# A change to a kernel

A Trainium2 kernel in Tile for eight cores. Each change is traced through the code before it is run; then its result is given, and at the end why.

## The inputs

From the reference program:

~~~python
D_MODEL = 1024
BATCH = 1
SEQ = 256
DEPTH = 2
GRID_W = 64
CTX_LEN = 256
D_FF = 2816
H_RET = 4
RET_DV = D_MODEL // H_RET
RET_DK = RET_DV // 2
RET_CHUNK = 128
H_DIFF = 8
DIFF_DV = D_MODEL // H_DIFF
DIFF_DH = DIFF_DV // 2
Q_BLOCK = 128
ROPE_BASE = 10000.0
RET_DECAY_EXP0 = 5.0
EPS = 1e-6
N_MOD = 9
SPLIT_SIZES = (H_RET * RET_DK, H_RET * RET_DK, H_RET * RET_DV, H_RET * RET_DV,
               H_DIFF * 2 * DIFF_DH, H_DIFF * 2 * DIFF_DH, H_DIFF * DIFF_DV, 2 * D_MODEL)
SPLIT_POINTS = tuple(int(v) for v in np.cumsum(SPLIT_SIZES)[:-1])
IN_WIDTH = int(sum(SPLIT_SIZES))
kernel_name = "hybrid_retention_diffattn_dit_block"
_drawn_inputs = setup_float32
def setup_float32(seed: int = 0) -> dict:
    key = jax.random.key(0)
    ks = jax.random.split(key, 15)
    f32 = jnp.float32
    nrm = lambda k, shape, s: s * jax.random.normal(k, shape, f32)
    decay0 = jnp.log(2.0 ** (RET_DECAY_EXP0 + jnp.arange(H_RET, dtype=f32)) - 1.0)
    return {
        "x": nrm(ks[0], (BATCH, SEQ, D_MODEL), 1.0),
        "c": nrm(ks[1], (BATCH, D_MODEL), 1.0),
        "ctx": nrm(ks[2], (BATCH, CTX_LEN, D_MODEL), 1.0),
        "c_ctx": nrm(ks[3], (D_MODEL,), 1.0),
        "w_ada": nrm(ks[4], (DEPTH, D_MODEL, N_MOD * D_MODEL), D_MODEL ** -0.5),
        "b_ada": nrm(ks[5], (DEPTH, N_MOD * D_MODEL), 0.02),
        "norm_w": 1.0 + nrm(ks[6], (DEPTH, 6, D_MODEL), 0.02),
        "ffn_w_in": nrm(ks[7], (DEPTH, 2, D_MODEL, 2 * D_FF), D_MODEL ** -0.5),
        "ffn_w_out": nrm(ks[8], (DEPTH, 2, D_FF, D_MODEL), D_FF ** -0.5),
        "w_in": nrm(ks[9], (DEPTH, D_MODEL, IN_WIDTH), D_MODEL ** -0.5),
        "w_out": nrm(ks[10], (DEPTH, D_MODEL, D_MODEL), D_MODEL ** -0.5),
        "ret_decay_logit": decay0[None, None, :] + nrm(ks[11], (DEPTH, 2, H_RET), 0.1),
        "ret_gn_w": 1.0 + nrm(ks[12], (DEPTH, H_RET * RET_DV), 0.02),
        "diff_lambda": nrm(ks[13], (DEPTH, 4, DIFF_DH), 0.1),
        "diff_subln_w": 1.0 + nrm(ks[14], (DEPTH, DIFF_DV), 0.02),
    }
def setup_float32(seed=0):
    import zlib
    import numpy as np
    out = dict(_drawn_inputs(seed))
    spreads = {}
    factors = {'ret_gn_w': 5.383, 'diff_lambda': 3.055, 'diff_subln_w': 4.861}
    for name, (base, spread) in spreads.items():
        noise = np.random.default_rng([zlib.crc32(name.encode()), seed]).standard_normal(out[name].shape)
        drawn = base * np.exp(spread * noise) if base else spread * noise
        out[name] = jnp.asarray(drawn.astype(out[name].dtype))
    for name, factor in factors.items():
        out[name] = (out[name] * factor).astype(out[name].dtype)
    return out
def setup_inputs():
    return {k: jnp.asarray(v).astype(jnp.bfloat16) for k, v in setup_float32(0).items()}
~~~

## The kernel

This version passes the check below.

~~~python
import bisect
import contextlib
import math
import numpy as np
import ml_dtypes
import concourse.bass as bass
from concourse import mybir
BF = mybir.dt.bfloat16
F32 = mybir.dt.float32
I32 = mybir.dt.int32
ACT = mybir.ActivationFunctionType
OP = mybir.AluOpType
AX = mybir.AxisListType
G8 = [list(range(8))]
EPS = 1e-6
RC2, RCA, RCB = 0.37551552, -3.3344152, 4.9974213
MAGIC = float(0x5F3759DF)
D = 1024
NCT = 8
T = 256
DFF = 2816
FT = (0, 128, 224)
AX8 = ("core_a", "core_b", "hbm")
def input_shard_spec():
    return {
        "x": (None, AX8, None),
        "ctx": (None, AX8, None),
        "c": (None, AX8),
        "c_ctx": (AX8,),
        "w_ada": (None, AX8, None),
        "ffn_w_out": (None, None, AX8, None),
        "w_out": (None, AX8, None),
    }
NTAB = 1024 + 512
NID = 704
def _pos():
    i = np.arange(128)
    return np.stack([(i // 16) * 32 + t * 16 + i % 16 for t in range(2)])
def _const_table():
    tab = np.zeros((128, NTAB), np.float64)
    p = np.arange(128)
    for t in range(2):
        pos = _pos()[t]
        ang = pos[None, :] * (10000.0 ** (-(p % 64) / 64.0))[:, None]
        rc = (p // 32) % 2
        pos2 = np.where(rc[:, None] == 0, pos[None, :] // 64, pos[None, :] % 64)
        ang2 = pos2 * (10000.0 ** (-(p % 16) / 16.0))[:, None]
        for k, a in enumerate((ang, ang2)):
            tab[:, t * 256 + k * 128:t * 256 + (k + 1) * 128] = np.cos(a)
            tab[:, 512 + t * 256 + k * 128:512 + t * 256 + (k + 1) * 128] = np.sin(a)
        for st in range(2):
            tab[:, 1024 + t * 256 + st * 128:1024 + t * 256 + (st + 1) * 128] = pos[None, :] - _pos()[st][:, None]
    return tab.astype(ml_dtypes.bfloat16)
def _ident_table():
    tab = np.zeros((128, NID), np.float64)
    tab[:, 0:128] = np.eye(128)
    tab[:, 128:256] = 1.0 / D
    tab[:, 512:576] = 1.0
    hi = float(np.float64(EPS).astype(ml_dtypes.bfloat16))
    tab[0, 384:512], tab[1, 384:512] = hi, EPS - hi
    for m in range(128):
        first = (m // 16) % 2 == 0
        tab[m + 16 if first else m - 16, 256 + m] = -1.0 if first else 1.0
        tab[(m + 64) % 128, 576 + m] = -1.0 if m < 64 else 1.0
    return tab.astype(ml_dtypes.bfloat16)
class _Nm:
    def __init__(self, name):
        self.name = name
class _PAP:
    def __init__(self, vt, ap, chain):
        self.vt, self.real, self.chain = vt, ap, chain
        self.tensor = _Nm(vt)
    def _do(self, m, a, k):
        return _PAP(self.vt, getattr(self.real, m)(*a, **k), self.chain + ((m, a, k),))
    def __getitem__(self, idx):
        return self._do("__getitem__", (idx,), {})
    def __getattr__(self, m):
        if m in ("rearrange", "unsqueeze", "broadcast_to", "bitcast"):
            return lambda *a, **k: self._do(m, a, k)
        return getattr(self.real, m)
    def on(self, base):
        for m, a, k in self.chain:
            base = getattr(base, m)(*a, **k)
        return base
class _Eng:
    def __init__(self, rec, real, name):
        self._r, self._e, self._n = rec, real, name
    def __getattr__(self, m):
        f = getattr(self._e, m)
        return lambda *a, **k: self._r.add(self._n, f, m, a, k)
def _is_ap(x):
    return hasattr(x, "tensor") and hasattr(x, "shape")
def _n(x):
    return int(np.prod(list(x.shape)[1:])) if len(x.shape) > 1 else 1
def _psum(x):
    return x.space == bass.MemoryType.PSUM
def _region(a):
    if isinstance(a, _PAP):
        return 0, 128, 1
    ps, pn = a.ap[0]
    ps = max(ps, 1)
    p0, off = divmod(a.offset, ps)
    m = 1
    for st, n in sorted(a.ap[1:]):
        if st == 0 or n == 1:
            continue
        if m == (1 << st) - 1 or (st == 1 and m == 1):
            m = (1 << (st * n)) - 1
        else:
            m = sum(m << (st * i) for i in range(n))
    return p0, p0 + pn, m << off
def _hit(a, b):
    return a[0] < b[1] and b[0] < a[1] and (a[2] & b[2]) != 0
class _Rec:
    LAT = {"PE": 200, "DVE": 150, "ACT": 155, "POOL": 0, "SP": 0, "GP": 200}
    def __init__(self):
        self.ops, self.hist, self.slots, self.first, self.gone = [], {}, {}, {}, set()
        self.prio, self.nvt, self.uses, self.banks = 1, 0, {}, []
    def tile(self, pool, bufs, shape, dt, tag=None, name=None):
        t = pool.tile(shape, dt, tag=tag or name, name=name)
        key = (id(pool), tag or name)
        seq = self.slots.setdefault(key, [])
        nm = t[:].tensor.name
        if len(seq) >= bufs:
            self.first[nm] = seq[-bufs]
        seq.append(nm)
        return t
    def psum(self, shape, dt=F32):
        nm = f"vb{self.nvt}"
        self.nvt += 1
        n = int(np.prod(shape[1:]))
        ap = _PAP(nm, self.banks[0][:], ())
        if dt == BF:
            ap = ap.bitcast(BF)
        ap = ap[0:shape[0], 0:n]
        if len(shape) == 3:
            ap = ap.rearrange("p (a b) -> p a b", a=shape[1])
        self.uses[nm] = 0
        return ap
    def add(self, eng, f, m, args, kw, reads=None, writes=None, dur=None, done=None, dma=0, lead=0):
        if reads is None:
            out = kw.get("out", args[0] if args else None)
            writes = [out] + ([kw["accum_out"]] if kw.get("accum_out") is not None else [])
            rest = list(args[(0 if "out" in kw else 1):]) + [v for k, v in kw.items() if k not in ("out", "accum_out")]
            reads = [a for a in rest if _is_ap(a)]
        if dur is None:
            dur = self.cost(eng, m, writes[0], reads, kw)
        i = len(self.ops)
        deps = set()
        vts = {a.tensor.name for a in list(reads) + list(writes) if isinstance(a, _PAP)}
        for v in vts:
            self.uses[v] += 1
        sp = eng == "SP"
        regs = [(a.tensor.name, _region(a)) for a in reads], [(a.tensor.name, _region(a)) for a in writes]
        for nm, r in regs[0]:
            assert nm not in self.gone, nm
            deps.update(j for j, w, q in self.hist.get(nm, ()) if w and _hit(r, q))
        for nm, r in regs[1]:
            h = self.hist.get(nm)
            if nm in self.first:
                self.gone.add(self.first[nm])
            if nm in self.first:
                deps.update(j for j, _, _ in self.hist.get(self.first[nm], ()))
            deps.update(j for j, _, q in (h or ()) if _hit(r, q) or (eng == "PE" and self.ops[j]["e"] == "PE"))
        for nm, r in regs[0]:
            self.hist.setdefault(nm, []).append((i, False, r))
        for nm, r in regs[1]:
            self.hist.setdefault(nm, []).append((i, True, r))
        self.ops.append(dict(vts=vts, pr=(self.prio, i), e=eng, f=f, m=m, a=args, k=kw, d=dur, done=done if done is not None else dur, deps=deps, dma=dma, lead=lead,
                             n=max(1, _n(kw["rhs"]) if "rhs" in kw else int(reads[0].shape[0]) if eng == "PE" else 1),
                             rows=int(reads[0].shape[0]) if eng == "PE" else 0,
                             w=writes[0].tensor.name))
        return i
    @staticmethod
    def cost(eng, m, out, reads, kw):
        n = _n(out)
        if eng == "PE":
            n = _n(kw["rhs"]) if "rhs" in kw else int(reads[0].shape[0])
            return max(n, 32) / 1.95
        n = max([n] + [_n(r) for r in reads])
        if eng == "ACT":
            return 51 + n / 1.2 + (0 if _psum(reads[0]) else 43) + (186 if kw.get("accum_out") is not None else 0)
        if eng == "DVE":
            sb = not any(_psum(r) for r in reads if _n(r) > 1) and not _psum(out)
            two = sb and all(mybir.dt.size(r.dtype) == 2 for r in reads + [out] if _n(r) > 1)
            if m in ("tensor_mul", "tensor_add", "tensor_sub", "tensor_tensor"):
                n = n / 2 if two else n
            elif m in ("tensor_scalar", "tensor_copy"):
                n = n / 4 if two else (n / 2 if sb else n)
            elif m == "reciprocal":
                n = 8 * n
            return 69 + n / 0.96
        return 300
    def emit(self, tc):
        ops = self.ops
        n = len(ops)
        succ = [[] for _ in range(n)]
        for i, o in enumerate(ops):
            for j in o["deps"]:
                succ[j].append(i)
        left = [len(o["deps"]) for o in ops]
        fin = [0.0] * n
        base = [300.0] * n
        free = dict.fromkeys(self.LAT, 300.0)
        dma = 0.0
        TICK, OFF, ENTRY = 8192 / 2.4, 8500.0, 3060
        cols = {}
        def clock(t):
            k = int((t + OFF) // TICK)
            if cols.get(k - 1, 0) < ENTRY:
                return 1.2
            return 2.4 if cols.get(k - 2, 0) < ENTRY else 1.95
        where, uses, last = {}, dict(self.uses), {}
        pset = {int(v[2:]) for o in ops if o["pr"][0] > 0 for v in o["vts"]}
        pend = sorted(pset)
        avail = {b: 0.0 for b in range(len(self.banks))}
        sp_next = [i for i, o in enumerate(ops) if o["e"] == "SP"]
        spp = 0
        ready = {i for i in range(n) if left[i] == 0}
        order = []
        while ready:
            m, cand = 1e18, []
            for i in ready:
                o = ops[i]
                if o["e"] == "SP" and i != sp_next[spp]:
                    continue
                est = max(free[o["e"]], base[i])
                new = [v for v in o["vts"] if v not in where]
                if new:
                    if o["pr"][0] > 0:
                        v = int(new[0][2:])
                        if len(avail) <= 1 + min(3, bisect.bisect_left(pend, v)):
                            continue
                    elif not avail:
                        continue
                    est = max(est, min(avail.values()))
                if "paced" in o:
                    est = max(est, dma - o["lead"] - 300)
                m = min(m, est)
                cand.append((est, i))
            est, i = min((c for c in cand if c[0] <= m + 30), key=lambda c: ops[c[1]]["pr"])
            o = ops[i]
            e = o["e"]
            for v in o["vts"]:
                if v not in where:
                    where[v] = min(avail, key=lambda q: avail[q])
                    del avail[where[v]]
                    if int(v[2:]) in pset:
                        pend.remove(int(v[2:]))
            if e == "PE":
                o["d"] = o["done"] = max(o["n"] / clock(est) + 2, 16 if clock(est) > 2 else 27)
                k = int((est + OFF) // TICK)
                cols[k] = cols.get(k, 0) + o["n"] * o["rows"] / 128
            if o["dma"]:
                st = max(est + o["lead"], dma + (750 if o.get("comm") == "rs" else 0))
                dma = st + o["dma"]
                fin[i] = max(est + o["done"], dma + (900 if e == "SP" else 250))
            else:
                fin[i] = est + o["done"]
            free[e] = est + o["d"]
            for v in o["vts"]:
                uses[v] -= 1
                last[v] = max(last.get(v, 0), fin[i] + self.LAT[e])
                if uses[v] == 0:
                    avail[where[v]] = last[v]
            if e == "SP":
                spp += 1
            o["t"] = est
            order.append(i)
            ready.discard(i)
            for j in succ[i]:
                p = ops[j]
                same = p["e"] == e
                lat = 0 if same and e in ("PE", "POOL", "SP") and not o["dma"] else self.LAT[e]
                base[j] = max(base[j], fin[i] + lat)
                left[j] -= 1
                if left[j] == 0:
                    ready.add(j)
        assert len(order) == n
        order.sort(key=lambda i: ops[i]["t"])
        done = sorted((fin[i], i) for i in order if ops[i]["e"] in ("PE", "DVE", "ACT"))
        for i in order:
            if "paced" in ops[i]:
                k = bisect.bisect_left(done, (ops[i]["t"], 0)) - 1
                if k >= 0 and done[k][0] > ops[i]["t"] - 2500:
                    ops[i]["gate"] = done[k][1]
        where_at = {i: k for k, i in enumerate(order)}
        groups = []
        for i in order:
            if "comm" in ops[i]:
                free_by = [j for j in ops[i]["deps"] if ops[j]["w"] != ops[i]["src"].tensor.name]
                if (ops[i]["comm"] == "ag" and groups and len(groups[-1]) < 3
                        and all(where_at[j] < where_at[groups[-1][0]] for j in free_by)):
                    groups[-1].append(i)
                else:
                    groups.append([i])
        head = {g[0]: (n, g) for n, g in enumerate(groups)}
        stack, cc, slot = contextlib.ExitStack(), None, {}
        def sub(x):
            return x.on(self.banks[where[x.vt]][:]) if isinstance(x, _PAP) else x
        for i in order:
            o = ops[i]
            if "comm" not in o:
                o["ins"] = o["f"](*[sub(x) for x in o["a"]], **{k: sub(v) for k, v in o["k"].items()})
                continue
            if i in head:
                stack.close()
                gn, g = head[i]
                cc = stack.enter_context(tc.collective(
                    replica_groups=G8, sems=len(g), stream=f"g{gn % 4}", shared_outs=[ops[j]["dst"] for j in g],
                    shared_ins=[ops[j]["src"] for j in g if ops[j]["comm"] == "rs"]))
                slot = dict(zip(g, cc.sems))
            rs = o["comm"] == "rs"
            kw = dict(reduce=o["pat"], op=OP.add) if rs else dict(repeat=o["pat"])
            inc = cc.remote_dma_broadcast_einops(o["dst"], o["src"], remote_sem=slot[i], **kw)
            cc.wait_inc(slot[i], inc, acquire=[o["dst"]], acquire_for_writing=[o["src"]] if rs else [])
        stack.close()
        return max(fin)
def kernel(tc, ins, outs):
    nc = tc.nc
    R = _Rec()
    V, S, PE = _Eng(R, nc.vector, "DVE"), _Eng(R, nc.scalar, "ACT"), _Eng(R, nc.tensor, "PE")
    GP = _Eng(R, nc.gpsimd, "POOL")
    with contextlib.ExitStack() as es:
        BUFS = {"wp": 1, "cp": 1, "ap": 2, "qp": 1, "mp": 1, "sp": 1}
        pools = {n: es.enter_context(tc.tile_pool(name=n, bufs=b)) for n, b in BUFS.items()}
        pp = es.enter_context(tc.tile_pool(name="ps", bufs=1, space=bass.MemoryType.PSUM))
        R.banks = [pp.tile([128, 512], F32, name=f"bank{i}") for i in range(8)]
        class _Pool:
            def __init__(self, n):
                self.n = n
            def tile(self, shape, dt, tag=None, name=None):
                return R.tile(pools[self.n], BUFS[self.n], shape, dt, tag=tag, name=name)
        wp, cp, ap, qp, mp, sp = (_Pool(n) for n in ("wp", "cp", "ap", "qp", "mp", "sp"))
        psum = R.psum
        def nbytes(x):
            return int(np.prod(list(x.shape))) * mybir.dt.size(x.dtype)
        idd = nc.inline_tensor(_ident_table(), name="identtab")
        tabd = nc.inline_tensor(_const_table(), name="consttab")
        idt = cp.tile([128, NID], BF, name="idt")
        tab = cp.tile([128, NTAB], BF, name="tab")
        xin = cp.tile([32, 2, D], BF, name="xin")
        cin = cp.tile([128, 2], BF, name="cin")
        adaA = wp.tile([128, 2048], BF, name="adaA")
        rows = cp.tile([96, 3, 128], BF, name="rows")
        def early(q, out, in_):
            R.add("SP", lambda: q.dma_start(out=out, in_=in_), "dma", (), {}, reads=[], writes=[out],
                  dur=200, done=1900, dma=max(100, nbytes(out) / 330), lead=1000)
        A, Q = nc.scalar, nc.sync
        early(Q, cin[:, 0:1], ins["c"].rearrange("o k -> k o"))
        early(A, cin[:, 1:2], ins["c_ctx"][:].unsqueeze(1))
        early(Q, adaA[:, 0:1024], ins["w_ada"][0][:, 0:1024])
        early(A, adaA[:, 1024:2048], ins["w_ada"][0][:, 1024:2048])
        early(Q, xin[:, 1, :], ins["ctx"][0])
        early(Q, idt[:], idd[:, :])
        early(Q, xin[:, 0, :], ins["x"][0])
        early(Q, rows[:, 0, :], ins["norm_w"].rearrange("l n (c p) -> (l n c) p", p=128))
        early(Q, rows[0:72, 1:3, :], ins["b_ada"].rearrange("l (j p) -> j l p", p=128))
        pid = nc.sync.partition_id()
        ident, onesd, rotm, rotr = idt[:, 0:128], idt[:, 128:256], idt[:, 256:384], idt[:, 576:704]
        epsr, one2 = idt[0:2, 384:512], idt[0:2, 512:544]
        adas, wins, wouts, mixw, mixo = {}, {}, {}, {}, {}
        def load(out, in_, eff=1.0):
            def emit():
                i = nc.sync.dma_start(out=out, in_=in_)
                g = R.ops[k].get("gate")
                if g is not None:
                    tc.add_manual_dep(i.ins, R.ops[g]["ins"].ins.name,
                                      mybir.DependencyInfo(mybir.DependencyClass.Sync, mybir.DependencyReason.DATA),
                                      reason="pace")
                return i
            k = R.add("SP", emit, "dma", (), {}, reads=[], writes=[out], dur=450, done=2100,
                      dma=max(100, eff * nbytes(out) / 330), lead=1030)
            R.ops[k]["paced"] = True
        def load_ada(l):
            t = wp.tile([128, 9216], BF, tag="ada", name=f"ada{l}")
            lo = 2048 if l == 0 else 0
            n = (9216 - lo) // 1024
            for i in range(n):
                a = lo + i * 1024
                load(t[:, a:a + 1024], ins["w_ada"][l][:, a:a + 1024])
            adas[l] = t
        def load_ffn_in(l, i):
            t = wp.tile([128, 8, 704], BF, tag=f"fi{(2 * l + i) % 3}", name=f"fi{l}{i}")
            src = ins["ffn_w_in"][l, i].rearrange("(k p) c -> p k c", p=128)
            for k in range(0, 8, 4):
                for h in range(2):
                    load(t[:, k:k + 4, h * 352:(h + 1) * 352],
                         src[:, k:k + 4, bass.ds(pid * 352 + h * DFF, 352)])
            wins[l, i] = t
        def load_ffn_out(l, i):
            t = wp.tile([128, 3, D], BF, tag=f"fo{(2 * l + i) % 3}", name=f"fo{l}{i}")
            src = ins["ffn_w_out"][l, i]
            load(t[:, 0:2, :], src[0:256, :].rearrange("(k p) c -> p k c", p=128))
            load(t[32:128, 2, :], src[256:352, :])
            V.memset(t[0:32, 2, :], 0.0)
            wouts[l, i] = t
        hd = pid // 2
        odd = pid % 2
        def load_mix(l):
            t = wp.tile([128, 8, 1280], BF, tag="mw", name=f"mw{l}")
            src = ins["w_in"][l].rearrange("(k p) c -> p k c", p=128)
            offs = [hd * 128, hd * 128 + 512, pid * 128 + 3072, pid * 128 + 4096,
                    pid * 128 + 1024, None, pid * 128 + 5120, pid * 128 + 2048,
                    pid * 128 + 6144, pid * 128 + 7168]
            offs[5] = hd * 256 + (1 - odd) * 128 + 1024
            for j in [0, 1, 2, 3, 4, 5, 6, 7, 8, 9]:
                for k in (0, 4):
                    load(t[:, k:k + 4, j * 128:(j + 1) * 128], src[:, k:k + 4, bass.ds(offs[j], 128)], 2.0)
            mixw[l] = t
            o = wp.tile([128, D], BF, name=f"mo{l}")
            load(o[:], ins["w_out"][l])
            mixo[l] = o
        load_ffn_in(0, 0)
        load_ffn_out(0, 0)
        load_ada(0)
        dl = cp.tile([128, 2, 2], BF, name="dl")
        lamv = cp.tile([128, 2, 4, 64], BF, name="lamv")
        wg = cp.tile([128, 2, 2, 128], BF, name="wg")
        for l in range(2):
            load(dl[:, l, :], ins["ret_decay_logit"][l][:, bass.ds(hd, 1)]
                 .rearrange("a b -> b a").partition_broadcast(128))
            load(lamv[:, l, :, :], ins["diff_lambda"][l].unsqueeze(0).partition_broadcast(128))
            load(wg[:, l, 0, :], ins["ret_gn_w"][l:l + 1, bass.ds(pid * 128, 128)].partition_broadcast(128))
            load(wg[:, l, 1, :], ins["diff_subln_w"][l:l + 1, :].partition_broadcast(128))
        load(tab[:], tabd[:, :])
        load_mix(0)
        load_ffn_in(0, 1)
        load_ffn_out(0, 1)
        cos4 = tab[:, 0:512].rearrange("p (t k q) -> p t k q", t=2, k=2)
        sin4 = tab[:, 512:1024].rearrange("p (t k q) -> p t k q", t=2, k=2)
        def tr(in_, pp, ff):
            t = psum([ff, pp], BF)
            PE.transpose(t[:], in_, ident[0:pp, 0:pp])
            return t
        th0 = cp.tile([128, 2], F32, name="th0")
        S.activation(th0[:], cin[:], ACT.Tanh, scale=0.5)
        sc = cp.tile([128, 2], F32, name="sc")
        V.scalar_tensor_tensor(sc[:], th0[:], 1.0, cin[:], op0=OP.add, op1=OP.mult)
        scb = cp.tile([128, 2], BF, name="scb")
        V.tensor_scalar(scb[:], sc[:], 0.5, None, op0=OP.mult)
        nwT = cp.tile([128, 2, 6, 8], F32, name="nwT")
        pt = tr(rows[0:96, 0, :], 96, 128)
        V.tensor_copy(nwT[:].rearrange("p l n c -> p (l n c)"), pt[:])
        baT = cp.tile([128, 2, 72], F32, name="baT")
        for l in range(2):
            pt = tr(rows[0:72, 1 + l, :], 72, 128)
            V.tensor_copy(baT[:, l, :], pt[:])
        mod = {}
        for l in range(2):
            mod[l] = cp.tile([128, 72, 2], F32, name=f"mod{l}")
        def ada(l, lo, hi, wt):
            n = hi - lo
            ps = psum([128, n, 2])
            for j in range(n):
                PE.matmul(ps[:, j, :], lhsT=wt[:, (lo + j) * 128:(lo + j + 1) * 128], rhs=scb[:],
                          start=True, stop=True)
            part = qp.tile([128, n, 2], F32, tag="adp", name="adp")
            S.copy(part[:], ps[:])
            allp = qp.tile([128, 8, n, 2], F32, tag="adall", name="adall")
            gather(allp[:], part[:], "R p j s -> S p R j s")
            V.tensor_reduce(mod[l][:, lo:hi, :], allp[:].rearrange("p r j s -> p j s r"), axis=AX.X, op=OP.add)
            V.tensor_tensor(mod[l][:, lo:hi, :], mod[l][:, lo:hi, :],
                            baT[:, l, lo:hi].unsqueeze(2).broadcast_to([128, n, 2]), op=OP.add)
        def comm(kind, dst, src, pat, **model):
            k = R.add("POOL", None, kind, (), {}, reads=[src], writes=[dst], **model)
            R.ops[k].update(comm=kind, dst=dst, src=src, pat=pat)
        def gather(dst, src, pat):
            comm("ag", dst, src, pat, dur=100, done=1370 + nbytes(dst) / 360, lead=400, dma=max(300, nbytes(dst) / 360))
        def scatter(dst, src):
            comm("rs", dst, src, "R p S f -> S p f", dur=800, done=1390 + nbytes(src) / 180, lead=1170, dma=nbytes(src) / 180)
        coef = {}
        BC = [128, 8, 16]
        def coef_ab(l, b, streams=(1, 0)):
            tmp = sp.tile([128, 8, 2], F32, tag="ctmp", name="ctmp")
            m = mod[l]
            V.scalar_tensor_tensor(tmp[:], m[:, (3 * b + 1) * 8:(3 * b + 2) * 8, :], 1.0,
                                   nwT[:, l, 2 * b, :].unsqueeze(2).broadcast_to([128, 8, 2]), op0=OP.add, op1=OP.mult)
            for s in streams:
                A = ap.tile(BC, BF, tag=f"coA{s}", name="co")
                S.mul(A[:], tmp[:, :, s].unsqueeze(2).broadcast_to(BC), RC2)
                B = ap.tile(BC, BF, tag=f"coB{s}", name="co")
                S.copy(B[:], m[:, 24 * b:24 * b + 8, s].unsqueeze(2).broadcast_to(BC))
                coef["A", l, b, s], coef["B", l, b, s] = A, B
        def coef_g(l, b, streams=(1, 0)):
            tmp = sp.tile([128, 8, 2], F32, tag="ctmp", name="ctmp")
            V.scalar_tensor_tensor(tmp[:], mod[l][:, (3 * b + 2) * 8:(3 * b + 3) * 8, :], (RC2 if b == 1 else 0.5 * RC2),
                                   nwT[:, l, 2 * b + 1, :].unsqueeze(2).broadcast_to([128, 8, 2]),
                                   op0=OP.mult, op1=OP.mult)
            for s in streams:
                Gt = ap.tile(BC, BF, tag=f"coG{s}", name="co")
                S.copy(Gt[:], tmp[:, :, s].unsqueeze(2).broadcast_to(BC))
                coef["G", l, b, s] = Gt
        xres = {}
        def load_res(s):
            pt = psum([128, 8, 32], BF)
            for c in range(8):
                PE.transpose(pt[:, c, :], xin[:, s, c * 128:(c + 1) * 128], ident[0:32, 0:32])
            for t in range(2):
                xt = cp.tile(BC, F32, name=f"xr{s}{t}")
                V.tensor_copy(xt[:], pt[:, :, t * 16:(t + 1) * 16])
                xres[s, t] = xt
        def rsq(v, n, tag, dt):
            y0 = sp.tile([128, n], F32, tag=f"ny{tag}", name="ny")
            V.tensor_scalar(y0[:].bitcast(I32), v.bitcast(I32), -0.5, MAGIC, op0=OP.mult, op1=OP.add)
            a = sp.tile([128, n], F32, tag=f"na{tag}", name="na")
            V.tensor_mul(a[:], y0[:], y0[:])
            w = sp.tile([128, n], F32, tag=f"nw{tag}", name="nw")
            V.tensor_mul(w[:], a[:], v)
            p = sp.tile([128, n], F32, tag=f"np{tag}", name="np")
            V.scalar_tensor_tensor(p[:], w[:], RCA, w[:], op0=OP.add, op1=OP.mult)
            r = sp.tile([128, n], dt, tag=f"nr{tag}", name="nr")
            V.scalar_tensor_tensor(r[:], p[:], RCB, y0[:], op0=OP.add, op1=OP.mult)
            return r
        def rstd_of(src, h):
            sq = sp.tile(BC, BF, tag=f"sq{h}", name="sq")
            S.activation(sq[:], src, ACT.Square)
            v = psum([128, 16])
            for c in range(8):
                PE.matmul(v[:], lhsT=onesd, rhs=sq[:, c, :], start=(c == 0), stop=False)
            PE.matmul(v[:], lhsT=epsr, rhs=one2[:, 0:16], start=False, stop=True)
            return rsq(v[:], 16, h, BF)[:].unsqueeze(1).broadcast_to(BC)
        def post(l, b, h, y):
            z = sp.tile(BC, BF, tag=f"z{h}", name="z")
            V.tensor_mul(z[:], y, coef["G", l, b, h[0]][:])
            r = rstd_of(y, h)
            u = sp.tile(BC, BF, tag=f"u{h}", name="u")
            V.tensor_mul(u[:], z[:], r)
            xt = xres[h]
            V.tensor_add(xt[:], xt[:], u[:])
        def pre(l, b, h):
            xt = xres[h]
            r = rstd_of(xt[:], h)
            xa = sp.tile(BC, BF, tag=f"xa{h}", name="xa")
            V.tensor_mul(xa[:], xt[:], coef["A", l, b, h[0]][:])
            h1 = sp.tile(BC, BF, tag=f"h1{h}", name="h1")
            V.tensor_mul(h1[:], xa[:], r)
            hh = sp.tile(BC, BF, tag=f"h{h}", name="h")
            V.tensor_add(hh[:], h1[:], coef["B", l, b, h[0]][:])
            hT = qp.tile([128, 8, 8, 16], BF, tag=f"hT{h}", name="hT")
            gather(hT[:], hh[:], "R p c t -> S p R c t")
            return hT
        def out_proj(h, nk, wt, rhs, scale):
            src = qp.tile([128, 8, 8, 16], BF, tag=f"src{h}", name="src")
            for cc in range(2):
                ps = psum([128, 4, 128])
                for c2 in range(4):
                    for i in range(nk):
                        PE.matmul(ps[:, c2, :], lhsT=wt(i, cc * 4 + c2), rhs=rhs(i), start=(i == 0), stop=(i == nk - 1))
                S.mul(src[:, :, cc * 4:cc * 4 + 4, :].rearrange("p r c t -> p c r t"),
                      ps[:].rearrange("p c (r t) -> p c r t", t=16), scale)
            y = ap.tile(BC, BF, tag=f"y{h}", name="y")
            scatter(y[:].rearrange("p c t -> p (c t)"), src[:].rearrange("p r c t -> p r (c t)"))
            return y[:]
        def ffn(l, i, h, hT):
            w, wo = wins[l, i], wouts[l, i]
            hid = sp.tile([128, 3, 128], BF, tag=f"hid{h}", name="hid")
            ps = [psum([128, 3, 128]), psum([128, 3, 128])]
            for half in range(2):
                for j, f0 in enumerate(FT):
                    for k in range(8):
                        PE.matmul(ps[half][:, j, :], lhsT=w[:, k, half * 352 + f0:half * 352 + f0 + 128],
                                  rhs=hT[:, :, k, :], start=(k == 0), stop=(k == 7))
            th = sp.tile([128, 3, 128], BF, tag=f"th{h[0]}", name="th")
            S.activation(th[:], ps[0][:], ACT.Tanh, scale=0.5)
            u = sp.tile([128, 3, 128], BF, tag=f"hu{h[0]}", name="hu")
            V.scalar_tensor_tensor(u[:], th[:], 1.0, ps[0][:], op0=OP.add, op1=OP.mult)
            V.tensor_mul(hid[:], u[:], ps[1][:])
            return out_proj(h, 3, lambda i2, c: wo[:, i2, c * 128:(c + 1) * 128], lambda i2: hid[:, i2, :], 0.5)
        P_, kv, hCs, Us, Ps = {}, {}, {}, {}, {}
        def proj(l, h, hT, full):
            s, t = h
            w = mixw[l]
            hC = qp.tile([128, 8, 128], BF, tag=f"hC{h}", name="hC")
            V.tensor_copy(hC[:].rearrange("p c (r t) -> p c r t", t=16), hT[:].rearrange("p r c t -> p c r t"))
            hCs[h] = hC
            if t == 0:
                kv[s] = (qp.tile([128, 4, 2, 128], BF, tag=f"qk{s}", name="qk"),
                         qp.tile([128, 2, 384], BF, tag=f"v{s}", name="vt"))
            qk, vt = kv[s]
            kinds = (0, 1, 2, 3) if full else (1, 3)
            ps = psum([128, len(kinds), 128])
            for n, c in enumerate(kinds):
                for k in range(8):
                    PE.matmul(ps[:, n, :], lhsT=w[:, k, c * 128:(c + 1) * 128], rhs=hC[:, k, :],
                              start=(k == 0), stop=(k == 7))
            if s == 0:
                raw = mp.tile([128, 4, 128], BF, tag="raw", name="raw")
                S.copy(raw[:], ps[:])
                pr = psum([128, 4, 128])
                PE.matmul(pr[:, 0:2, :], lhsT=rotr, rhs=raw[:, 0:2, :], start=True, stop=True)
                PE.matmul(pr[:, 2:4, :], lhsT=rotm, rhs=raw[:, 2:4, :], start=True, stop=True)
                t1 = mp.tile([128, 4, 128], BF, tag="t1", name="t1")
                t2 = mp.tile([128, 4, 128], BF, tag="t2", name="t2")
                B4 = [128, 2, 2, 128]
                def v4(x):
                    return x.rearrange("p (a b) q -> p a b q", a=2)
                V.tensor_mul(v4(t1[:]), v4(raw[:]), cos4[:, t].unsqueeze(2).broadcast_to(B4))
                V.tensor_mul(v4(t2[:]), v4(pr[:]), sin4[:, t].unsqueeze(2).broadcast_to(B4))
                V.tensor_add(qk[:, :, t, :], t1[:], t2[:])
            elif full:
                S.copy(qk[:, :, t, :], ps[:])
            else:
                S.copy(qk[:, 1::2, t, :], ps[:])
            pv = psum([128, 384])
            for k in range(8):
                PE.matmul(pv[:], lhsT=hC[:, k, :], rhs=w[:, k, 512:896], start=(k == 0), stop=(k == 7))
            S.copy(vt[:, t, :], pv[:])
        def gates(l, h):
            w, hC = mixw[l], hCs[h]
            pg = psum([128, 384])
            for k in range(8):
                PE.matmul(pg[:], lhsT=hC[:, k, :], rhs=w[:, k, 896:1280], start=(k == 0), stop=(k == 7))
            U = mp.tile([128, 2, 128], BF, tag=f"U{h}", name="U")
            th = mp.tile([128, 384], BF, tag=f"gth{h}", name="gth")
            S.activation(th[:], pg[:], ACT.Tanh, scale=0.5)
            u1 = mp.tile([128, 128], BF, tag=f"gu{h}", name="gu")
            V.scalar_tensor_tensor(u1[:], th[:, 0:128], 1.0, pg[:, 0:128], op0=OP.add, op1=OP.mult)
            u2 = mp.tile([128, 128], BF, tag=f"gu2{h}", name="gu2")
            V.scalar_tensor_tensor(u2[:], th[:, 128:256], 1.0, u1[:], op0=OP.add, op1=OP.mult)
            V.tensor_mul(U[:, 0, :], u2[:], P_["wgs"][:, l, 0, :])
            V.scalar_tensor_tensor(U[:, 1, :], th[:, 256:384], 1.0, P_["wgs"][:, l, 1, :], op0=OP.add, op1=OP.mult)
            Us[h] = U
        def scores(l, h):
            s, t = h
            src = [1, 0] if s == 0 else [1]
            ns = len(src)
            qk = kv[s][0]
            Z = sp.tile([128, 2], F32, tag=f"Z{h}", name="Z")
            Ps[h] = [Z]
            for c in range(2):
                ps = psum([128, ns * 256])
                for g, q in enumerate(src):
                    PE.matmul(ps[:, g * 256:(g + 1) * 256], lhsT=qk[64 * c:64 * c + 64, 2, t, :],
                              rhs=kv[q][0][64 * c:64 * c + 64, 3, :, :], start=True, stop=True)
                nm = sp.tile([128, 1], F32, tag=f"nm{h}{c}", name="nm")
                V.reduce_max(nm[:], ps[:], axis=AX.X, negate=True)
                p = qp.tile([128, ns * 256], BF, tag=f"P{h}{c}", name="P")
                S.activation(p[:], ps[:], ACT.Exp, bias=nm[:], accum_out=Z[:, c:c + 1])
                Ps[h].append(p)
        def attn(l, h):
            s, t = h
            src = [1, 0] if s == 0 else [1]
            ns = len(src)
            qk = kv[s][0]
            ps = psum([128, 2 * ns, 128])
            for g, q in enumerate(src):
                for st in range(2):
                    PE.matmul(ps[:, 2 * g + st, :], lhsT=kv[q][0][:, 1, st, :], rhs=qk[:, 0, t, :], start=True, stop=True)
            ST = qp.tile([128, 2 * ns, 128], BF, tag=f"ST{h}", name="ST")
            M = P_["M"][l]
            V.tensor_mul(ST[:], ps[:], M[:, t, 4 - 2 * ns:4, :] if s == 1 else M[:, t])
            py = psum([128, 256])
            for st in range(2 * ns):
                PE.matmul(py[:], lhsT=ST[:, st, :], rhs=kv[src[st // 2]][1][:, st % 2, 0:256],
                          start=(st == 0), stop=(st == 2 * ns - 1))
            mv = sp.tile([128, 3], F32, tag=f"mv{h}", name="mv")
            ysb = mp.tile([128, 128], F32, tag=f"ysb{h}", name="ysb")
            bs = sp.tile([128, 6], F32, tag=f"bs{h}", name="bs")
            V.bn_stats(bs[:], py[:])
            V.bn_aggr(mv[:, 0:2], bs[:])
            S.copy(ysb[:], py[:, 0:128])
            Z, P = Ps[h][0], Ps[h][1:]
            rz = sp.tile([128, 2], F32, tag=f"rz{h}", name="rz")
            V.reciprocal(rz[:], Z[:])
            V.tensor_mul(rz[:, 1:2], rz[:, 1:2], P_["nlam"][:, l:l + 1])
            Dg = mp.tile([128, 2, 128], BF, tag=f"Dg{h}", name="Dg")
            for c in range(2):
                V.tensor_scalar(Dg[:, c, :], ident, rz[:, c:c + 1], None, op0=OP.mult)
            pa = psum([128, 2 * ns, 128])
            for st in range(2 * ns):
                for c in range(2):
                    PE.matmul(pa[:, st, :], lhsT=P[c][:, st * 128:(st + 1) * 128], rhs=Dg[:, c, :],
                              start=(c == 0), stop=(c == 1))
            at = mp.tile([128, 2 * ns, 128], BF, tag=f"at{h}", name="at")
            S.copy(at[:], pa[:])
            po = psum([128, 128])
            for st in range(2 * ns):
                PE.matmul(po[:], lhsT=at[:, st, :], rhs=kv[src[st // 2]][1][:, st % 2, 256:384],
                          start=(st == 0), stop=(st == 2 * ns - 1))
            junk = mp.tile([128, 128], BF, tag=f"junk{h}", name="junk")
            S.activation(junk[:], po[:], ACT.Square, scale=128.0 ** -0.5, accum_out=mv[:, 2:3])
            ms = sp.tile([128, 2], F32, tag=f"ms{h}", name="ms")
            V.tensor_scalar(ms[:], mv[:, 1:3], EPS, None, op0=OP.add)
            rn = rsq(ms[:], 2, f"m{h}", F32)
            U = Us[h]
            yn = mp.tile([128, 128], BF, tag=f"yn{h}", name="yn")
            V.tensor_scalar(yn[:], ysb[:], mv[:, 0:1], rn[:, 0:1], op0=OP.subtract, op1=OP.mult)
            yu = mp.tile([128, 128], BF, tag=f"yu{h}", name="yu")
            V.tensor_mul(yu[:], yn[:], U[:, 0, :])
            m2 = mp.tile([128, 128], BF, tag=f"m2{h}", name="m2")
            V.scalar_tensor_tensor(m2[:], po[:], rn[:, 1:2], U[:, 1, :], op0=OP.mult, op1=OP.mult)
            m3 = mp.tile([128, 128], BF, tag=f"m3{h}", name="m3")
            V.tensor_add(m3[:], m2[:], yu[:])
            pT = psum([128, 128], BF)
            PE.transpose(pT[:], m3[:], ident)
            mT = qp.tile([128, 128], BF, tag=f"mT{h}", name="mT")
            V.tensor_copy(mT[:], pT[:])
            wo = mixo[l]
            return out_proj(h, 1, lambda i2, c: wo[:, c * 128:(c + 1) * 128], lambda i2: mT[:], 1.0)
        def setup_decay():
            dlf = cp.tile([128, 4], F32, name="dlf")
            V.tensor_copy(dlf[:], dl[:].rearrange("p l d -> p (l d)"))
            dab = cp.tile([128, 4], F32, name="dab")
            V.tensor_scalar(dab[:], dlf[:], -1.0, None, op0=OP.mult)
            V.tensor_tensor(dab[:], dab[:], dlf[:], op=OP.max)
            S.activation(dab[:], dab[:], ACT.Exp, scale=-1.0)
            S.activation(dab[:], dab[:], ACT.Ln, bias=1.0)
            lg = cp.tile([128, 4], F32, name="lg")
            V.tensor_scalar(lg[:], dlf[:], 0.0, None, op0=OP.min)
            V.tensor_sub(lg[:], lg[:], dab[:])
            P_["lg"] = lg
        def setup_mix():
            lg = P_["lg"]
            lprod = cp.tile([128, 2, 2, 64], F32, name="lprod")
            V.tensor_tensor(lprod[:], lamv[:, :, 0::2, :], lamv[:, :, 1::2, :], op=OP.mult)
            lsum = cp.tile([128, 4], F32, name="lsum")
            V.tensor_reduce(lsum[:], lprod[:].rearrange("p l a d -> p (l a) d"), axis=AX.X, op=OP.add)
            S.activation(lsum[:], lsum[:], ACT.Exp)
            nlam = cp.tile([128, 2], F32, name="nlam")
            lsv = lsum[:].rearrange("p (l a) -> p l a", a=2)
            V.tensor_sub(nlam[:], lsv[:, :, 1], lsv[:, :, 0])
            lam_init = [0.8 - 0.6 * math.exp(-0.3 * l) for l in range(2)]
            for l in range(2):
                V.tensor_scalar(nlam[:, l:l + 1], nlam[:, l:l + 1], -lam_init[l], None, op0=OP.add)
            wgs = cp.tile([128, 2, 2, 128], BF, name="wgs")
            for l in range(2):
                V.tensor_scalar(wgs[:, l, 0, :], wg[:, l, 0, :], 0.25 * RC2, None, op0=OP.mult)
                V.tensor_scalar(wgs[:, l, 1, :], wg[:, l, 1, :], 0.5 * (1.0 - lam_init[l]) * RC2, None, op0=OP.mult)
            dist = tab[:, 1024:1536].rearrange("p (t a) -> p t a", t=2)
            lnk = cp.tile([128, 1], F32, name="lnk")
            V.memset(lnk[:], -0.5 * math.log(128.0))
            M = {l: cp.tile([128, 2, 4, 128], BF, name=f"M{l}") for l in range(2)}
            for i, (o, sgn, off, cmp) in enumerate(((2, 1.0, 0.0, OP.is_ge), (2, -1.0, 0.0, OP.is_le),
                                                    (0, 1.0, 256.0, None), (0, -1.0, 256.0, None))):
                dd = qp.tile([128, 2, 256], F32, tag=f"src{(1, i % 2)}", name="dd")
                V.tensor_scalar(dd[:], dist, sgn, off, op0=OP.mult, op1=OP.max if cmp else OP.add)
                if cmp:
                    mk = mp.tile([128, 2, 256], BF, tag="raw", name="mk")
                    V.tensor_scalar(mk[:], dist, 0.0, None, op0=cmp)
                for l in range(2):
                    dst = M[l][:, :, o:o + 2, :].rearrange("p t a q -> p t (a q)")
                    e = dst if i % 2 == 0 else mp.tile([128, 2, 256], BF, tag="t1", name="e")[:]
                    S.activation(e, dd[:], ACT.Exp, scale=lg[:, 2 * l + i % 2:2 * l + i % 2 + 1], bias=lnk[:])
                    if cmp:
                        V.tensor_mul(e, e, mk[:])
                    if i % 2:
                        V.tensor_add(dst, dst, e)
            P_.update(nlam=nlam, wgs=wgs, M=M)
        def scale_dq(l):
            wq = mixw[l][:, :, 256:384]
            V.tensor_scalar(wq, wq, 0.125, None, op0=OP.mult)
        def at(p, f):
            def g(*a, **k):
                old, R.prio = R.prio, p
                r = f(*a, **k)
                R.prio = old
                return r
            return g
        post, pre = at(0, post), at(0, pre)
        coef_ab, coef_g, setup_mix, setup_decay = (at(2, f) for f in (coef_ab, coef_g, setup_mix, setup_decay))
        scale_dq = at(2, scale_dq)
        at(-1, ada)(0, 0, 16, adaA)
        load_res(1)
        load_res(0)
        at(-1, coef_ab)(0, 0)
        C, X = [(1, 0), (1, 1)], [(0, 0), (0, 1)]
        hs, ys = {}, {}
        for h in C + X:
            hs[h] = pre(0, 0, h)
        setup_decay()
        for l in range(2):
            last = l == 1
            for n, h in enumerate(C + X):
                ys[h] = ffn(l, 0, h, hs[h])
                if l == 0 and n == 0:
                    ada(0, 16, 72, adas[0])
                    coef_g(0, 0)
                    coef_ab(0, 1)
            if l == 0:
                load_ada(1)
                load_ffn_in(1, 0)
                load_ffn_out(1, 0)
            for h in C:
                post(l, 0, h, ys[h])
                hs[h] = pre(l, 1, h)
            if l == 0:
                setup_mix()
            scale_dq(l)
            for h in X:
                post(l, 0, h, ys[h])
                hs[h] = pre(l, 1, h)
            for h in C:
                proj(l, h, hs[h], not last)
            if not last:
                for h in C:
                    scores(l, h)
                for h in C:
                    gates(l, h)
                for h in C:
                    ys[h] = attn(l, h)
            for h in X:
                proj(l, h, hs[h], True)
            for h in X:
                scores(l, h)
            for h in X:
                gates(l, h)
            for h in X:
                ys[h] = attn(l, h)
            if l == 0:
                load_mix(1)
                load_ffn_in(1, 1)
                load_ffn_out(1, 1)
                coef_g(0, 1)
                coef_ab(0, 2)
                ada(1, 0, 72, adas[1])
                coef_g(0, 2)
            else:
                coef_g(1, 1, (0,))
                coef_ab(1, 2, (0,))
                coef_g(1, 2, (0,))
            act = X if last else C + X
            for h in act:
                post(l, 1, h, ys[h])
                hs[h] = pre(l, 2, h)
            for h in act:
                ys[h] = ffn(l, 1, h, hs[h])
            if l == 0:
                coef_ab(1, 0)
                coef_g(1, 0)
                coef_ab(1, 1)
            for h in act:
                post(l, 2, h, ys[h])
                if not last:
                    hs[h] = pre(l + 1, 0, h)
        R.prio = 0
        fins = []
        for t in range(2):
            xb = cp.tile(BC, BF, name=f"xb{t}")
            V.tensor_copy(xb[:], xres[0, t][:])
            pt = psum([16, 8, 128], BF)
            for c in range(8):
                PE.transpose(pt[:, c, :], xb[:, c, :], ident)
            xo = qp.tile([16, D], BF, tag=f"src{(0, t)}", name="xo")
            S.copy(xo[:, 0:512], pt[:, 0:4, :].rearrange("t c f -> t (c f)"))
            V.tensor_copy(xo[:, 512:1024], pt[:, 4:8, :].rearrange("t c f -> t (c f)"))
            fin = wp.tile([16, 8, D], BF, tag=("ada", "mw")[t], name=f"fin{t}")
            gather(fin[:], xo[:], "R p f -> S p R f")
            fins.append(fin)
        with tc.manual_schedule():
            est = R.emit(tc)
        print("model", est)
        ov = outs[0][0].rearrange("(r t p) f -> t p r f", t=2, p=16)
        nc.sync.dma_start(out=ov[0], in_=fins[0][:])
        nc.scalar.dma_start(out=ov[1], in_=fins[1][:])
~~~

## The check

Each version is built for the chip and then run in the instruction-level simulator with its race detector on. The run must end, and the outputs must be finite and agree with the reference within bounds. A version can fail by a data race, a semaphore race, a deadlock, NaN or inf, wrong values, a read of memory that it has not written, or a refusal by the build. The simulator fills memory that was never written with NaN and refuses most reads of bytes that still belong to an earlier tile. Tile gives a tile its slot at its first write; tiles of one tag take their slots in the order in which the code first writes them, while other ready work may be reordered; a deadlock over slots is found when the kernel is built.

## Change 1, to the kernel above

~~~diff
--- before.py
+++ after.py
@@ -179,7 +179,7 @@
             return max(n, 32) / 1.95
         n = max([n] + [_n(r) for r in reads])
         if eng == "ACT":
-            return 51 + n / 1.2 + (0 if _psum(reads[0]) else 43) + (186 if kw.get("accum_out") is not None else 0)
+            return (2600 if ACT.Ln in kw.values() else 0) + 51 + n / 1.2 + (0 if _psum(reads[0]) else 43) + (186 if kw.get("accum_out") is not None else 0)
         if eng == "DVE":
             sb = not any(_psum(r) for r in reads if _n(r) > 1) and not _psum(out)
             two = sb and all(mybir.dt.size(r.dtype) == 2 for r in reads + [out] if _n(r) > 1)
@@ -204,6 +204,7 @@
         free = dict.fromkeys(self.LAT, 300.0)
         dma = 0.0
         TICK, OFF, ENTRY = 8192 / 2.4, 8500.0, 3060
+        WARM, warm = 3400, []
         cols = {}
         def clock(t):
             k = int((t + OFF) // TICK)
@@ -248,6 +249,17 @@
                     if int(v[2:]) in pset:
                         pend.remove(int(v[2:]))
             if e == "PE":
+                if order and est - free[e] > 400 and any(avail[q] <= free[e] for q in avail):
+                    wb = min(avail, key=lambda q: avail[q])
+                    t = free[e] + 5
+                    while t + 256 / clock(t) + 60 < est:
+                        k = int((t + OFF) // TICK)
+                        if cols.get(k, 0) < WARM:
+                            warm.append((t, wb))
+                            cols[k] = cols.get(k, 0) + 256
+                            t += 256 / clock(t) + 3
+                        else:
+                            t = (k + 1) * TICK - OFF + 1
                 o["d"] = o["done"] = max(o["n"] / clock(est) + 2, 16 if clock(est) > 2 else 27)
                 k = int((est + OFF) // TICK)
                 cols[k] = cols.get(k, 0) + o["n"] * o["rows"] / 128
@@ -284,6 +296,7 @@
                 k = bisect.bisect_left(done, (ops[i]["t"], 0)) - 1
                 if k >= 0 and done[k][0] > ops[i]["t"] - 2500:
                     ops[i]["gate"] = done[k][1]
+        order.sort(key=lambda i: (ops[i]["t"], i))
         where_at = {i: k for k, i in enumerate(order)}
         groups = []
         for i in order:
@@ -295,10 +308,14 @@
                 else:
                     groups.append([i])
         head = {g[0]: (n, g) for n, g in enumerate(groups)}
+        emit_seq = sorted([(ops[i]["t"], 0, i) for i in order] + [(t, 1, b) for t, b in warm])
         stack, cc, slot = contextlib.ExitStack(), None, {}
         def sub(x):
             return x.on(self.banks[where[x.vt]][:]) if isinstance(x, _PAP) else x
-        for i in order:
+        for _, kind, i in emit_seq:
+            if kind:
+                self.fill(self.banks[i])
+                continue
             o = ops[i]
             if "comm" not in o:
                 o["ins"] = o["f"](*[sub(x) for x in o["a"]], **{k: sub(v) for k, v in o["k"].items()})
@@ -705,7 +722,7 @@
             V.tensor_scalar(dab[:], dlf[:], -1.0, None, op0=OP.mult)
             V.tensor_tensor(dab[:], dab[:], dlf[:], op=OP.max)
             S.activation(dab[:], dab[:], ACT.Exp, scale=-1.0)
-            S.activation(dab[:], dab[:], ACT.Ln, bias=1.0)
+            S.activation(dab[:], dab[:], func=ACT.Ln, bias=1.0)
             lg = cp.tile([128, 4], F32, name="lg")
             V.tensor_scalar(lg[:], dlf[:], 0.0, None, op0=OP.min)
             V.tensor_sub(lg[:], lg[:], dab[:])
@@ -834,6 +851,7 @@
                 if not last:
                     hs[h] = pre(l + 1, 0, h)
         R.prio = 0
+        R.fill = lambda b: nc.tensor.matmul(b[:, 0:256], lhsT=ident, rhs=idt[:, 0:256], start=True, stop=True)
         fins = []
         for t in range(2):
             xb = cp.tile(BC, BF, name=f"xb{t}")
~~~

### Trace

1. The hunks, in order.
 - `cost`: adds 2600 to an ACT op whose keyword values contain `ACT.Ln`. It changes model time only.
 - `emit`, setup: `WARM, warm = 3400, []`.
 - `emit`, PE branch: when the model sees a PE gap over 400 and a free bank, pairs `(t, wb)` go into `warm`, and `cols` is charged 256 for each.
 - After the first sort: a second sort of `order` by `(t, i)`.
 - Emission: `emit_seq` merges the ops with the warm entries, and a warm entry calls `self.fill(self.banks[i])`.
 - `setup_decay`: the Ln activation passes its function as `func=`.
 - `kernel`: `R.fill` is a matmul into `b[:, 0:256]` that reads `ident` (`idt[:, 0:128]`) and `idt[:, 0:256]`, with `start=True, stop=True`.

2. The cost term. Could `ACT.Ln in kw.values()` miss its op or disturb the recorder? In `add`, `rest` now takes `ACT.Ln` from the keywords, and `_is_ap` drops it because it has no `tensor` and `shape`. The output is still `args[0]` and the input `args[1]`. The keyword form exists for this one line, so the test finds it. Only the modelled duration grows, and the recorder's `deps` do not come from durations. Closed.

3. The second sort. Could a tie in `t` put a reader ahead of its producer? A successor's `base` is at least `fin[i] + lat`, and `fin` exceeds `t` by a positive duration for every op: 100 or more for POOL and SP, at least 16 for PE, 51 or more for ACT and DVE. A dependent pair therefore never ties. Closed by `base[j] = max(base[j], fin[i] + lat)`.

4. The bank that a fill writes. Question: can a fill overwrite a live accumulation group? The loop that assigns `where[v]` runs before the PE branch and does `del avail[where[v]]`, so the bank of the pending op is not a candidate. A bank returns to `avail` only when `uses[v] == 0`, at `last[v]`, which is past its last reader's finish. The guard needs some `avail[q] <= free[e]`, and `wb` is the minimum, so it satisfies the guard. The fill's `t` is at least `free[e] + 5`, hence it is emitted after that last reader.

5. The next owner of the same bank. Every virtual bank is first written by a PE op: `PE.matmul` with `start` true on its first pass, or a transpose. PE ops are placed in rising `free["PE"]`, so that op comes after the fill. The Trainium skill's PSUM page says that a `first_mm` matmul clears the bits of the whole 2 KiB bank on the quadrants it writes. A fill on a free bank thus breaks no open group, and the next owner's start clears them again. The fill's 256 fp32 columns take 1024 of 2048 bytes. Its write to a bank an ACT or DVE op has read goes through the traced tile `bank{i}`, so it is ordered after that read. No collision follows here.

6. The fill's operands. `lhsT=ident` is 128 by 128, `rhs` is 128 by 256, both bf16 in SBUF, and the output is fp32 in PSUM. These are legal for TensorE. Who writes `idt`? Only `early(Q, idt[:], idd[:, :])`, and that call is recorded as an SP op whose lambda issues the DMA when the emission loop reaches it. The fill bypasses `R.add`, so nothing in `deps` ties it to that DMA. Question: is every fill emitted after the DMA?

7. Times of the early DMAs. SP starts at 300 and each `early` op has `dur=200`. In recorded order: `cin` column 0 at 300, `cin` column 1 at 500, `adaA` first half at 700, `adaA` second half at 900, `xin` ctx at 1100, `idt` at 1300. SP ops are forced into that order by `sp_next`, and the early ones are not paced. The `idt` DMA is therefore emitted at model time 1300.

8. The first PE op. Transfer ends in the model:
 - `cin` 0: start 1300, end 1400, `fin` 2300.
 - `cin` 1: start 1500, end 1600, `fin` 2500.
 - `adaA` first half: 262144 / 330 = 794, start 1700, end about 2494, `fin` about 3394.
 - `idt`: 180224 / 330 = 546 behind the second `adaA` half and ctx, end about 4033, `fin` about 4933.
 The tanh on `cin` runs from 2500 for about 96, and the two DVE ops behind it make `scb` usable near 3192. The first `ada` matmul reads `adaA[:, 0:128]` and `scb`, and does not read `idt`; its `est` is about 3394. The transposes wait for `idt` and come later.

9. The guard at that op. `order` is not empty: SP DMAs, memsets and the `cin` chain precede it. `free["PE"]` is still 300, so `est - free[e]` is about 3094, above 400. All banks but the one just taken have `avail` 0.0, which is at most 300. The guard passes.

10. The loop by hand. `t = 305`; `k = int(8805 / 3413.3) = 2`; `clock` looks at `cols.get(1, 0) = 0`, below 3060, so it returns 1.2. `305 + 213 + 60` is below 3394 and `cols.get(2, 0)` is below 3400, so `(305, wb)` is appended. The step is 213.3 + 3. The next entries are about 521, 738, 954, 1170, 1387 and 1603; after seven, `cols[2]` is 1792, so the cap does not bite. Entries continue in tick 3 until about 3100.

11. Placement in `emit_seq`. Sorting by `t` gives the ops at 300, then the fill at 305, the `cin` DMA at 500, the fill at 521, and so on. Fills at 305, 521, 738, 954 and 1170 stand ahead of the `idt` DMA at 1300. Each reads `idt[:, 0:256]`. Under `with tc.manual_schedule()` the loop issues them in this order, and the read is traced before the only write. Tile gives `idt` its slot at its first write, so the first fill reads a tile that has neither data nor a slot. A dependency could only make the DMA wait for the read, never the reverse.

12. Could it be harmless because the fill result is discarded? The next owner of the bank overwrites it, so a NaN product would not reach an output. The check, however, counts a read of unwritten memory as a failure in itself, and this read precedes the first write on every schedule.

13. Remaining places. The fill's address of `wb` and the open collective context bring nothing new: ordinary ops are already emitted inside that context. The gates come from `done`, which lists only real ops, so no gate names a fill.

14. Weighing. Steps 4 and 5 close the bank reuse. Steps 7 to 11 do not close: five warm matmuls read `idt` before its DMA is issued, with certainty from the model's numbers. No other fault competes. The forecast is a failure as a read of never-written memory, met at the first fill, either when the build traces it or when the simulator runs it.

Verdict before the run: it reads memory that it has not written, or goes out of bounds (chance of passing: 6 in 100).

### Result

The version read memory that it had not written, or went out of bounds.

~~~text
concourse.bass_interp.WorkerFailure: Worker process crashed during simulation: 1 (exit code 1), 2 (exit code 1), 4 (exit code 1), 5 (exit code 1), 6 (exit code 1), 7 (exit code 1), 8 (exit code 1)
Worker 1 raised RuntimeError: Attempt to read data for sbuf tensor idt_123 (id: 6) accessed memory that's uninitialized
(The other workers' errors are in this exception's `raised`, and on stderr.)
~~~

## Trying a fix

Step 11 found this: the fill at model time 305 is emitted before the DMA at 1300, so worker 1 reports `idt_123` uninitialized. The repair must hold every fill behind the recorded write of `idt`, which its bypass of `R.add` left out of the model.

~~~diff
--- before.py
+++ after.py
@@ -206,4 +206,5 @@
         TICK, OFF, ENTRY = 8192 / 2.4, 8500.0, 3060
         WARM, warm = 3400, []
+        fill_dma = self.hist[self.fill_src][0][0]
         cols = {}
         def clock(t):
@@ -250,7 +251,7 @@
                         pend.remove(int(v[2:]))
             if e == "PE":
-                if order and est - free[e] > 400 and any(avail[q] <= free[e] for q in avail):
+                if fin[fill_dma] > 0 and est - free[e] > 400 and any(avail[q] <= free[e] for q in avail):
                     wb = min(avail, key=lambda q: avail[q])
-                    t = free[e] + 5
+                    t = max(free[e] + 5, fin[fill_dma])
                     while t + 256 / clock(t) + 60 < est:
                         k = int((t + OFF) // TICK)
@@ -852,4 +853,5 @@
                     hs[h] = pre(l + 1, 0, h)
         R.prio = 0
+        R.fill_src = idt[:].tensor.name
         R.fill = lambda b: nc.tensor.matmul(b[:, 0:256], lhsT=ident, rhs=idt[:, 0:256], start=True, stop=True)
         fins = []
~~~

The first history entry of `idt` is its only DMA, issued at 1300 and finished near 4933 in the model. No fill can now sort before it, and the traced read then waits for the real transfer. Later gaps keep their fills, in banks whose last use is already emitted and whose next owner starts later. The remaining risk is the changed schedule and the many extra matmuls, of which the first run showed nothing. Chance of passing: 85 in 100.

The patched version passed the check.

The pass confirms that ordering the fills behind the write of `idt` removes the fault; the patched version was not run on a chip. It cures the order. The fills in the first idle gap are given up, since none may start before about 4933. The `fin[fill_dma] > 0` guard and the `max` start were not tested apart. The code shows no other unrecorded input to mend; the fill's output bank is unrecorded too, but steps 4 and 5 show that its placement is safe.

## Why change 1 failed

The rule that decides the case, that unwritten memory may as a rule not be read, comes from the check. Before the change every reader of `idt` went through `R.add`, so `deps` held it behind the load. Chip harm is not run. By the code and the Trainium skill's PSUM page, the fill's product is discarded: the bank's next owner begins with a `start` write or a transpose, which overwrites, and its readers take only what it wrote.

The trace in hindsight. Steps 7 and 11 decided it.

Step 8 is false in "its `est` is about 3394" and in `scb` usable "near 3192". Three `V.memset(t[0:32, 2, :], 0.0)` of 1024 elements (`fo00`, `fo01`, `fo10`) are ready at the start, each about 1136, and hold DVE until about 3707. `sc` then ends near 3778 and `scb` is usable near 4148, which becomes the first matmul's time. Step 9's "about 3094" is therefore about 3848, and step 10's "until about 3100" is about 3770, the start of the last fill. The first five fill times do not move. In the patched version this gap ends before the load of `idt` does, so it holds no fill.

Step 14 left open build or simulator; the message settles simulation.

To carry over. When filler instructions are inserted outside a recorder that tracks dependencies, check that the bytes each filler reads are written by instructions emitted before it, starting from the engine's initial idle gap.
